# A change to a kernel

A Trainium2 kernel in Tile. Each change is traced through the code before it is run; then its result is given, and at the end why.

## The inputs

From the reference program:

~~~python
D_MODEL = 1024
BATCH = 1
SEQ = 2048
DEPTH = 1
D_MIX = D_MODEL
HEAD_DIM = 64
A_WIDTH = D_MIX // 4
A_BLOCKS = A_WIDTH // HEAD_DIM
A_BLOCK = HEAD_DIM
CONV_W = 4
LRU_C = 8.0
B_WIDTH = 3 * D_MIX // 8
B_HEADS = B_WIDTH // HEAD_DIM
B_DK = HEAD_DIM
B_DV = HEAD_DIM
B_FDIM = B_HEADS * B_DK
CHUNK = 64
C_WIDTH = D_MIX - A_WIDTH - B_WIDTH
C_HEADS = C_WIDTH // HEAD_DIM
C_HEAD = HEAD_DIM
C_LORA_W = 64
C_LORA_A = 64
C_LORA_G = 128
C_COLS = 3 * C_WIDTH + C_LORA_W + C_LORA_A + C_LORA_G
P_SIZES = (A_WIDTH, A_WIDTH, B_FDIM, B_FDIM, B_WIDTH, B_WIDTH, C_COLS)
P_WIDTH = 2 * A_WIDTH + 2 * B_FDIM + 2 * B_WIDTH + C_COLS
D_FF = -(-8 * D_MODEL // (3 * 256)) * 256
NORM_EPS = 1e-6
GN_EPS = 64e-5
kernel_name = 'hybrid_rglru_hgrn2_rwkv7_block'
_first_inputs = setup_inputs
_narrow_inputs = setup_inputs
~~~

The reference program's inputs, by name, type and shape:

~~~text
x: float32 [1, 2048, 1024]
c: float32 [1, 1024]
norm1_g: float32 [1, 1024]
norm2_g: float32 [1, 1024]
ada_w: float32 [1, 1024, 6144]
ada_b: float32 [1, 6144]
w_in: float32 [1, 1024, 3456]
conv_w: float32 [1, 4, 256]
conv_b: float32 [1, 256]
rg_w: float32 [1, 4, 64, 64]
rg_b: float32 [1, 256]
ig_w: float32 [1, 4, 64, 64]
ig_b: float32 [1, 256]
lru_lam: float32 [1, 256]
hgrn_lb: float32 [1, 384]
rwkv_mu: float32 [1, 1408]
rwkv_w0: float32 [1, 384]
rwkv_w_up: float32 [1, 64, 384]
rwkv_a0: float32 [1, 384]
rwkv_a_up: float32 [1, 64, 384]
rwkv_g_up: float32 [1, 128, 384]
rwkv_k_k: float32 [1, 384]
rwkv_k_a: float32 [1, 384]
rwkv_r_k: float32 [1, 6, 64]
rwkv_lnx_w: float32 [1, 384]
rwkv_lnx_b: float32 [1, 384]
mix_beta: float32 [1, 1024]
w_out: float32 [1, 1024, 1024]
ffn_w_gate: float32 [1, 1024, 2816]
ffn_w_up: float32 [1, 1024, 2816]
ffn_w_down: float32 [1, 2816, 1024]
final_g: float32 [1024]
~~~

## The kernel

This version passes the check below.

~~~python
from contextlib import contextmanager
from itertools import chain, islice, zip_longest
import numpy as np
import concourse.bass as bass
import concourse.tile as tile
from concourse import mybir
from concourse._compat import with_exitstack
F = mybir.dt.float32
R = mybir.dt.float32r
I8 = mybir.dt.int8
AF = mybir.ActivationFunctionType
OP = mybir.AluOpType
PSUM = bass.MemoryType.PSUM
T = 2048
D = 1024
FF = 2816
TB = 512
KC = D // 128
NB = T // TB
NF = FF // 128
NIN = 27
NCH = TB // 64
NG = TB // 128
EPS = 1e-6
GN_EPS = 64e-5
DEC = 0.6065306597126334
PCOLS = {}
IN_ORDER = (25, 26, 19, 16, 22, 7, 4, 10, 13, 0, 2, 20, 17, 23, 8, 5, 11, 14, 1, 3, 21, 18, 24, 9, 6, 12, 15)
def _param_cols():
    n = 0
    for name, k in (("c", 8), ("n1", 8), ("n2", 8), ("ada_b", 48), ("conv_w", 8), ("conv_b", 2), ("rg_b", 2),
                    ("ig_b", 2), ("lam", 2), ("lb", 3), ("mu", 11), ("w0", 3), ("a0", 3), ("k_k", 3), ("k_a", 3),
                    ("r_k", 3), ("lnx_w", 3), ("lnx_b", 3), ("beta", 8), ("final_g", 8)):
        PCOLS[name] = (n, n + k)
        n += k
    return n
NPAR = _param_cols()
@with_exitstack
def hybrid_kernel(ctx, tc, x, par, ada_w, w_in, rgw, igw, w_up, a_up, g_up, w_out,
                  w_gate, w_upf, w_down, cst, msk, out):
    nc = tc.nc
    V, A, G, PE, SP = nc.vector, nc.scalar, nc.gpsimd, nc.tensor, nc.sync
    cp = ctx.enter_context(tc.tile_pool(name="cp", bufs=1))
    dp = ctx.enter_context(tc.tile_pool(name="dp", bufs=1))
    mp = ctx.enter_context(tc.tile_pool(name="mp", bufs=1))
    pp = ctx.enter_context(tc.tile_pool(name="pp", bufs=1, space=PSUM))
    clock = {"load": 0, "feed": 1000000, "mix": 2000000, "dense": 3000000}
    levels = ["feed"]
    tc.cur_priority = clock["feed"]
    @contextmanager
    def level(name):
        clock[levels[-1]] = tc.cur_priority
        levels.append(name)
        tc.cur_priority = clock[name]
        yield
        clock[name] = tc.cur_priority
        levels.pop()
        tc.cur_priority = clock[levels[-1]]
    def act(o, i, f=AF.Copy, **k):
        return A.activation(o, i, f, **k)
    def stt(o, a, s, b, op0, op1):
        return V.scalar_tensor_tensor(o, a, s, b, op0=op0, op1=op1)
    def ts(o, a, s1, s2, op0, op1):
        return V.tensor_scalar(o, a, s1, s2, op0=op0, op1=op1)
    NBUF = {"tr": 10, "th": 8}
    def tile_of(tag, dt=F):
        return mp.tile([128, 520], dt, name=tag, bufs=NBUF[tag])
    def tr_():
        return tile_of("tr")[:, 0:TB]
    def tr65_():
        return tile_of("tr").rearrange("p (c t) -> p c t", t=65)
    def th_():
        return tile_of("th")[:, 0:TB]
    def bank(tag, bufs):
        return pp.tile([128, 512], F, name=tag, bufs=bufs)
    def pm_():
        return bank("pm", 2)
    def ph_():
        return bank("ph", 1)
    def xs_():
        return dp.tile([128, TB], F, name="xs", bufs=13)
    def parts_():
        return dp.tile([128, TB], R, name="hh", bufs=16), dp.tile([128, TB], R, name="hl", bufs=16)
    P = cp.tile([128, NPAR], F, name="P")
    SP.dma_start(P, par)
    def pc(name, i=0):
        a, b = PCOLS[name]
        assert a + i < b
        return P[:, a + i:a + i + 1]
    def pcs(name):
        a, b = PCOLS[name]
        return P[:, a:b]
    def raw_w(src):
        w = dp.tile([128, TB], F, name="wr", bufs=3)
        SP.dma_start(w[:, :src.shape[1]], src)
        return w
    cs = cp.tile([128, 8], F, name="cs")
    act(cs, pcs("c"), AF.Sigmoid)
    V.tensor_mul(cs, cs, pcs("c"))
    ab = PCOLS["ada_b"][0]
    Q = cp.tile([128, 80], F, name="Q")
    A1, B1 = Q[:, 64:72], Q[:, 72:80]
    aones = cp.tile([128, 128], R, name="aones")
    V.memset(aones.bitcast(F), 1.0)
    ones = cp.tile([128, 128], F, name="ones")
    V.memset(ones, 1.0)
    epsc = cp.tile([128, 3], F, name="epsc")
    V.memset(epsc[:, 0:1], EPS)
    V.memset(epsc[:, 1:2], GN_EPS)
    V.memset(epsc[:, 2:3], 1e-12)
    eps_n, eps_g, eps_k = epsc[:, 0:1], epsc[:, 1:2], epsc[:, 2:3]
    Q2 = cp.tile([128, 32], F, name="Q2")
    A2, B2, G1, G2 = Q2[:, 0:8], Q2[:, 8:16], Q2[:, 16:24], Q2[:, 24:32]
    ADA = {0: B1, 1: A1, 2: G1, 3: B2, 4: A2, 5: G2}
    def ada_tile(w, part, half, k):
        c = part * D + half * 512
        SP.dma_start(w, ada_w[k * 128:(k + 1) * 128, c:c + 512])
    def ada(part, half, tile, bank_, acc_, pe=()):
        h = slice(half * 4, half * 4 + 4)
        dst, o = ADA[part][:, h], ab + part * 8
        acc, p = None, None
        def product(w, x):
            for j in range(4):
                PE.matmul(p[:, j:j + 1], w[:, j * 128:(j + 1) * 128], x, start=(first and j == 0), stop=False,
                          skip_group_check=True)
        for k in range(KC):
            with level("feed"):
                w = tile()
                ada_tile(w, part, half, k)
                if k in pe:
                    first = p is None
                    p = p if p is not None else bank_()
                    product(w, cs[:, k:k + 1])
                elif acc is not None:
                    stt(acc, w, cs[:, k:k + 1], acc, OP.mult, OP.add)
                else:
                    acc = acc_()
                    ts(acc, w, cs[:, k:k + 1], None, OP.mult, OP.bypass)
            yield
        with level("feed"):
            first = p is None
            p = p if p is not None else bank_()
            product(acc, ones[:, 0:1])
            V.tensor_add(dst, p[:, 0:4], P[:, o:o + 8][:, h])
            if part in (1, 4):
                stt(dst, dst, 1.0, pcs("n1" if part == 1 else "n2")[:, h], OP.add, OP.mult)
    def ada_rest():
        for part in range(2, 6):
            for half in range(2):
                yield from ada(part, half, lambda: dp.tile([128, TB], F, name="wr", bufs=3), lambda: bank("pd", 3), xs_)
    def split(src, hi, lo):
        act(hi, src)
        G.tensor_sub(lo, src, hi.bitcast(F))
    def split_v(src, hi, lo):
        i = act(hi, src)
        V.tensor_sub(lo, src, hi.bitcast(F))
        return i
    def w_parts():
        return dp.tile([128, TB], R, name="wh", bufs=4), dp.tile([128, TB], R, name="wl", bufs=4)
    def load_w(src, fn):
        ws = []
        with level("load"):
            for c in range(0, src.shape[1], TB):
                n = min(TB, src.shape[1] - c)
                w = raw_w(src[:, c:c + n])
                hi, lo = w_parts()
                fn(w[:, :n], hi[:, :n], lo[:, :n])
                ws.append((hi, lo))
        return ws
    def project(h, *cols):
        ps = [bank("pd", 3) for ws in cols]
        tot = 3 * len(h)
        with level("dense"):
            for k, (hh, hl) in enumerate(h):
                c = slice((k % 4) * 128, (k % 4 + 1) * 128)
                for p, ws in zip(ps, cols):
                    wh, wl = ws[k // 4]
                    for n, (a, b) in enumerate(((wh, hh), (wh, hl), (wl, hh)), 3 * k):
                        PE.matmul(p, a[:, c], b, start=(n == 0), stop=(n == tot - 1))
        return ps
    def blocksum(src, p, tag):
        n = src.shape[1]
        hi = tile_of(tag, R)[:, 0:n]
        lo = tile_of(tag, R)[:, 0:n]
        p = p[:, 0:n]
        split_v(src, hi, lo)
        PE.matmul(p, bones, hi, start=True, stop=False)
        return p, PE.matmul(p, bones, lo, start=False, stop=True)
    def order(i, j):
        tc.add_manual_dep(i.ins, j.ins.name,
                          mybir.DependencyInfo(mybir.DependencyClass.NoSync, mybir.DependencyReason.DATA),
                          reason="order of issue")
    def rsqrt_of(r, p, scale, eps, table=None):
        p, mm = p
        if table is None:
            table = A.preload_act_table_set("natural_log")
            order(table, mm)
        order(act(r, p, AF.Ln, scale=scale, bias=eps), table)
        act(r, r, AF.Exp, scale=-0.5)
        return r
    def square_sum(s, t, k):
        s, last = s or (None, None)
        if last is not None:
            if s is None:
                s = last
            else:
                V.tensor_add(s, s, last)
        q = xs_()
        if k == KC - 1:
            V.tensor_mul(q, t, t)
        else:
            act(q, t, AF.Square)
        return s, q
    def rstd_of(s):
        s, last = s
        hi, lo = w_parts()
        table = A.preload_act_table_set("natural_log")
        order(table, split_v(s, hi, lo))
        p = bank("pd", 3)
        PE.matmul(p, aones, hi, start=True, stop=False)
        PE.matmul(p, aones, lo, start=False, stop=False)
        PE.matmul(p, ones, last, start=False, stop=True)
        r = dp.tile([128, TB], F, name="rstd", bufs=2)
        return rsqrt_of(r, (p, None), 1.0 / D, eps_n, table)
    def load_x(src, b, k):
        t = xs_()
        SP.dma_start(t, src[k, :, b * TB:(b + 1) * TB])
        return t
    def x_stats(bs, step):
        for b in bs:
            s = None
            for k in range(KC):
                with level("feed"):
                    s = square_sum(s, load_x(x, b, k), k)
                if k % step == step - 1:
                    yield
            with level("feed"):
                RS[b] = rstd_of(s)
    def make_h(xt, rs, gain, shift, table=None, ks=range(KC)):
        hs = []
        def low(k, t, hi, lo):
            stt(lo, t, shift[:, k:k + 1], hi.bitcast(F), OP.add, OP.subtract)
            hs.append((hi, lo))
        todo = []
        for k in ks:
            t = xs_()
            stt(t, xt(k), gain[:, k:k + 1], rs, OP.mult, OP.mult)
            hi, lo = parts_()
            i = act(hi, t, AF.Identity, bias=shift[:, k:k + 1])
            todo.append((k, t, hi, lo))
            if len(todo) > 2:
                low(*todo.pop(0))
        for a in todo:
            low(*a)
        if table is not None:
            order(A.preload_act_table_set(table), i)
        return hs
    def drain(it):
        for _ in it:
            pass
    RS = {}
    with level("feed"):
        xt, xsum = [], None
        first = zip_longest(*(ada(part, 0, tile, ph_, th_) for part, tile in ((1, tr_), (0, th_))))
        for k in range(KC):
            xt.append(load_x(x, 0, k))
            xsum = square_sum(xsum, xt[k], k)
            next(first)
        rs = rstd_of(xsum)
        drain(first)
        head = IN_ORDER[:2]
        W = {c: load_w(w_in[c], split_v) for c in head}
        h0 = make_h(lambda k: xt[k], rs, A1, B1, ks=range(4))
        drain(zip_longest(*(ada(part, 1, tile, ph_, th_, (0, 1)) for part, tile in ((1, tr_), (0, th_)))))
        h0 += make_h(lambda k: xt[k], rs, A1, B1, ks=range(4, KC))
    def norm1(b):
        with level("feed"):
            return make_h(lambda k: load_x(x, b, k), RS.pop(b), A1, B1)
    with level("mix"):
        C = mp.tile([128, 256 + 520], F, name="C")
        SP.dma_start(C, cst[:, 128:])
        ident = C[:, 0:128]
        gmask = C[:, 128:256]
        d0 = C[:, 256:776]
        M = mp.tile([128, 3, TB // 2], I8, name="M")
        for l in range(3):
            w = th_()[:, 0:TB // 2]
            SP.dma_start(w, msk[:, l * TB // 2:(l + 1) * TB // 2])
            V.tensor_copy(M[:, l, :], w)
        bones = cp.tile([128, 128], R, name="bones")
        w = th_()
        SP.dma_start(w[:, 0:128], cst[:, 0:128])
        V.tensor_copy(bones, w[:, 0:128])
        omu, nkk, oka, lb, olb = Q[:, 0:11], Q[:, 11:14], Q[:, 14:17], Q[:, 17:20], Q[:, 20:23]
        sp, nsp8, sp8 = Q[:, 24:26], Q[:, 26:28], Q[:, 28:30]
        s1, s2, s3 = Q[:, 32:35], Q[:, 35:38], Q[:, 38:41]
        ts(omu, pcs("mu"), -1.0, 1.0, OP.mult, OP.add)
        ts(nkk, pcs("k_k"), -1.0, None, OP.mult, OP.bypass)
        ts(oka, pcs("k_a"), -1.0, 1.0, OP.mult, OP.add)
        V.tensor_sub(s1, pcs("lb"), pcs("lb"))
        act(s1, s1, AF.Exp)
        V.reciprocal(s2, s1)
        V.tensor_mul(s1, s1, s2)
        V.tensor_sub(lb, s1, s1)
        ts(olb, lb, -1.0, 1.0, OP.mult, OP.add)
        act(s1[:, 0:2], pcs("lam"), AF.Abs)
        act(s1[:, 0:2], s1[:, 0:2], AF.Exp, scale=-1.0)
        ts(s2[:, 0:2], s1[:, 0:2], 1.0, None, OP.add, OP.bypass)
        act(s3[:, 0:2], s2[:, 0:2], AF.Ln)
        ts(s2[:, 0:2], s2[:, 0:2], -1.0, None, OP.add, OP.bypass)
        ts(sp, s2[:, 0:2], 0.0, None, OP.is_equal, OP.bypass)
        V.tensor_add(s2[:, 0:2], s2[:, 0:2], sp)
        V.tensor_add(s3[:, 0:2], s3[:, 0:2], sp)
        V.reciprocal(s2[:, 0:2], s2[:, 0:2])
        V.tensor_mul(s3[:, 0:2], s3[:, 0:2], s2[:, 0:2])
        V.tensor_mul(s3[:, 0:2], s3[:, 0:2], s1[:, 0:2])
        ts(s2[:, 0:2], pcs("lam"), -1.0, 0.0, OP.mult, OP.max)
        V.tensor_add(sp, s2[:, 0:2], s3[:, 0:2])
        ts(nsp8, sp, -8.0, None, OP.mult, OP.bypass)
        ts(sp8, sp, 8.0, None, OP.mult, OP.bypass)
        wau = mp.tile([128, 384], F, name="wau")
        SP.dma_start(wau[0:64], w_up)
        SP.dma_start(wau[64:128], a_up)
        gup = mp.tile([128, 384], F, name="gup")
        SP.dma_start(gup, g_up)
        rgt = mp.tile([128, 2, 128], F, name="rgt")
        igt = mp.tile([128, 2, 128], F, name="igt")
        for j in range(2):
            SP.dma_start(rgt[:, j, :], rgw[j])
            SP.dma_start(igt[:, j, :], igw[j])
    pcar = cp.tile([128, 11], F, name="pcar")
    V.memset(pcar, 0.0)
    Hc = cp.tile([128, 3, 64], F, name="Hc")
    V.memset(Hc, 0.0)
    pd = tc.dram_tile([NIN, 128, T], F, name="pd")
    yd = tc.dram_tile([KC, 128, T], F, name="yd")
    def load_p(t, c, b):
        A.dma_start(t, pd[c, :, b * TB:(b + 1) * TB])
        return t
    def shifted(b, i, t):
        p = tile_of("tr")
        V.tensor_copy(p[:, 7:8], pcar[:, i:i + 1])
        load_p(p[:, 8:520], 16 + i, b)
        V.tensor_copy(pcar[:, i:i + 1], p[:, 519:520])
        act(t, p[:, 8:520], AF.Copy, scale=omu[:, i:i + 1])
        stt(t, p[:, 7:519], pc("mu", i), t, OP.mult, OP.add)
        return t
    def lora(b):
        t1 = mp.tile([128, TB], F, name="l1", bufs=1)
        shifted(b, 9, t1)
        act(t1[0:64], t1[0:64], AF.Tanh)
        t2 = mp.tile([128, TB], F, name="l2", bufs=1)
        shifted(b, 10, t2)
        act(t2, t2, AF.Sigmoid)
        return t1, t2
    HD = ((slice(0, 64), slice(64, 128)), (slice(64, 128), slice(0, 64)))
    def c64(t):
        return t.rearrange("p (c t) -> p c t", t=64)
    def rwkv(b, pr, lr):
        cols = slice(pr * 128, (pr + 1) * 128)
        l1, l2 = lr
        k = shifted(b, 3 + pr, tr_())
        pz = pm_()
        PE.matmul(pz, wau[0:64, cols], l1[0:64], start=True, stop=True)
        sc = tr65_()
        V.memset(sc[:, :, 0:1], 0.0)
        act(sc[:, :, 1:65], c64(pz), AF.Sigmoid, bias=pc("w0", pr))
        pz = pm_()
        PE.matmul(pz, wau[64:128, cols], l1[64:128], start=True, stop=True)
        a = tr_()
        act(a, pz, AF.Sigmoid, bias=pc("a0", pr))
        cum = tr65_()
        V.tensor_tensor_scan(cum.rearrange("p c t -> p (c t)"), d0, sc.rearrange("p c t -> p (c t)"), 0.0,
                             op0=OP.mult, op1=OP.add)
        E = tr65_()
        act(E, cum, AF.Exp, scale=-DEC)
        Ei = tr_()
        act(c64(Ei), cum[:, :, 1:65], AF.Exp, scale=DEC)
        sq = tr_()
        act(sq, k, AF.Square, scale=pc("k_k", pr))
        rn = rsqrt_of(sq, blocksum(sq, pm_(), "tr"), 1.0, eps_k)
        kap = tr_()
        stt(kap, k, nkk[:, pr:pr + 1], rn, OP.mult, OP.mult)
        KG = mp.tile([128, 2, NCH, 128], F, name="KG", bufs=1)
        BK = mp.tile([128, NCH, 128], F, name="BK", bufs=1)
        GB = mp.tile([128, NCH, 128], F, name="GB", bufs=1)
        VS = mp.tile([128, 2, NCH, 64], F, name="VS", bufs=1)
        for e in range(2):
            s, o = HD[e]
            V.tensor_mul(KG[s, e, :, 0:64], c64(kap)[s], E[s, :, 0:64])
        stt(kap, kap, -1.0, a, OP.mult, OP.mult)
        for e in range(2):
            s, o = HD[e]
            V.tensor_mul(BK[s, :, e * 64:e * 64 + 64], c64(kap)[s], c64(Ei)[s])
        ts(a, a, pc("k_a", pr), oka[:, pr:pr + 1], OP.mult, OP.add)
        V.tensor_mul(k, k, a)
        for e in range(2):
            s, o = HD[e]
            V.tensor_mul(BK[s, :, 64 - e * 64:128 - e * 64], c64(k)[s], c64(Ei)[s])
        r = shifted(b, pr, tr_())
        for e in range(2):
            s, o = HD[e]
            V.tensor_mul(KG[s, e, :, 64:128], c64(r)[s], E[s, :, 1:65])
        we = mp.tile([128, NCH], F, name="we", bufs=2)
        V.tensor_copy(we, E[:, :, 64])
        stt(r, r, pc("r_k", pr), k, OP.mult, OP.mult)
        v = shifted(b, 6 + pr, tr_())
        pb, _ = blocksum(r, pm_(), "tr")
        p = pm_()
        for g in range(NG):
            PE.transpose(p[:, g * 128:(g + 1) * 128], v[:, g * 128:(g + 1) * 128], ident)
        mean = mp.tile([128, NG, 2], F, name="mean", bufs=2)
        p4 = p.rearrange("p (g e v) -> p g e v", e=2, v=64)
        V.tensor_reduce(mean, p4, axis=mybir.AxisListType.X, op=OP.add)
        for e in range(2):
            s, o = HD[e]
            for par in range(2):
                t = slice(par * 64, par * 64 + 64)
                stt(VS[o, e, par:NCH:2, :], mean[t, :, e:e + 1].to_broadcast([64, NG, 64]), -1.0 / 64, p4[t, :, e, :],
                    OP.mult, OP.add)
        bonus = v
        V.tensor_mul(bonus, v, pb)
        for q in range(0, NCH, 4):
            for e in range(2):
                s, o = HD[e]
                p = pm_()
                for c in range(q, q + 4):
                    PE.matmul(p[:, (c - q) * 128:(c - q + 1) * 128], BK[s, c, :], KG[s, e, c, :], start=True, stop=True)
                pv = p.rearrange("p (c t) -> p c t", t=128)
                V.tensor_mul(GB[s, q:q + 4, :], pv[s], gmask[s, None, :].to_broadcast([64, 4, 128]))
                V.tensor_mul(KG[o, e, q:q + 4, :], pv[o], gmask[o, None, :].to_broadcast([64, 4, 128]))
        for q in range(0, NCH, 4):
            p = pm_()
            for c in range(q, q + 4):
                PE.transpose(p[:, (c - q) * 128:(c - q + 1) * 128], BK[:, c, :], ident)
            act(BK[:, q:q + 4, :], p.rearrange("p (c t) -> p c t", t=128))
        nd = tc.dram_tile([4 * NCH, 32, 32], F, name=f"nd{b}_{pr}")
        for blk in range(4):
            b2 = blk % 2
            A.dma_start(nd[blk * NCH:(blk + 1) * NCH].rearrange("c j i -> j c i"),
                         GB[32 * blk:32 * blk + 32, :, 32 * b2:32 * b2 + 32])
        NL = mp.tile([128, 32, 32], F, name="NL", bufs=1)
        NX = mp.tile([128, 8, 32], F, name="NX", bufs=1)
        n4 = nd.rearrange("b (m g) i -> b m g i", g=4)
        for g in range(4):
            quarter = slice(32 * g, 32 * g + 32)
            A.dma_start(NL[quarter], nd)
            A.dma_start(NX[quarter], n4[:, :, g, :])
        for j in range(1, 31):
            m, n = (j + 3) // 4, 31 - j
            tmp = mp.tile([128, 72], F, name="ftmp", bufs=1)
            tv = tmp[:, :m * n].rearrange("p (c i) -> p c i", i=n)
            V.tensor_mul(tv, NX[:, 0:m, j:j + 1].to_broadcast([128, m, n]),
                         NL[:, j:j + 1, j + 1:32].to_broadcast([128, m, n]))
            V.tensor_add(NX[:, 0:m, j + 1:32], NX[:, 0:m, j + 1:32], tv)
        xd = tc.dram_tile([4 * NCH, 32, 32], F, name=f"xd{b}_{pr}")
        x4 = xd.rearrange("b (m g) i -> b m g i", g=4)
        for g in range(4):
            quarter = slice(32 * g, 32 * g + 32)
            V.memset(NX[quarter].rearrange("p m i -> p (m i)")[:, g:256:36], 1.0)
            A.dma_start(x4[:, :, g, :], NX[quarter])
        for blk in range(4):
            b2 = blk % 2
            A.dma_start(GB[32 * blk:32 * blk + 32, :, 32 * b2:32 * b2 + 32],
                         xd[blk * NCH:(blk + 1) * NCH].rearrange("c l i -> l c i"))
        XT = tr_().rearrange("p (two c t) -> p two c t", two=2, t=32)
        X1, TTt = XT[:, 0], XT[:, 1]
        for e in range(2):
            lo, up = slice(64 * e, 64 * e + 32), slice(64 * e + 32, 64 * e + 64)
            for c in range(NCH):
                V.transpose(X1[lo, c, :], GB[lo, c, 0:32])
            p = pm_()
            pv = p.rearrange("p (c t) -> p c t", t=64)
            for c in range(NCH):
                PE.matmul(pv[up, c, 0:32], GB[lo, c, 32:64], X1[lo, c, :], start=True, stop=True)
            V.tensor_copy(TTt[up], pv[up, :, 0:32])
            p = pm_()
            pv = p.rearrange("p (c t) -> p c t", t=64)
            for c in range(NCH):
                PE.matmul(pv[lo, c, 0:32], TTt[up, c, :], GB[up, c, 32:64], start=True, stop=True)
            V.tensor_copy(GB[lo, :, 32:64], pv[lo, :, 0:32])
        for e in range(2):
            s, o = HD[e]
            V.tensor_copy(VS[s, e, 0, :], Hc[s, pr, :])
        py = bank("py", 1)
        for c in range(NCH):
            pcn = pp.tile([128, 3, 64], F, name="pc", bufs=1)
            for e in range(2):
                s, o = HD[e]
                PE.matmul(pcn[s, 0, :], KG[:, e, c, 0:64], VS[:, e, c, :], start=True, stop=True)
            hw = mp.tile([128, 64], F, name="hw", bufs=2)
            w = we[:, c:c + 1]
            for e in range(2):
                s, o = HD[e]
                act(hw[s], VS[s, e, c, :], AF.Copy, scale=w[s])
            rs = mp.tile([128, 64], F, name="rs", bufs=2)
            V.tensor_copy(rs, pcn[:, 0, :])
            prev = None
            for e in range(2):
                s, o = HD[e]
                i1 = PE.matmul(pcn[s, 1, :], GB[s, c, 0:64], rs[s], start=True, stop=True)
                if prev is not None:
                    order(i1, prev)
                prev = PE.matmul(py[s, c * 64:c * 64 + 64], VS[:, e, c, :], KG[:, e, c, 64:128], start=(c == 0),
                                 stop=False, skip_group_check=True)
                order(prev, i1)
            V.tensor_copy(VS[0:64, 0, c, :], pcn[0:64, 1, :])
            V.tensor_copy(VS[64:128, 1, c, :], pcn[64:128, 1, :])
            last = None
            for e in range(2):
                s, o = HD[e]
                i1 = PE.matmul(py[s, c * 64:c * 64 + 64], VS[s, e, c, :], GB[s, c, 64:128], start=False, stop=True,
                               skip_group_check=True)
                i2 = PE.matmul(pcn[s, 2, :], BK[:, c, e * 64:e * 64 + 64], VS[:, e, c, :], start=True, stop=True)
                order(i2, i1)
                if last is not None:
                    order(i1, last)
                last = i2
            for e in range(2):
                s, o = HD[e]
                dst = VS[s, e, c + 1, :] if c + 1 < NCH else Hc[s, pr, :]
                stt(dst, pcn[s, 2, :], w[s], hw[s], OP.mult, OP.add)
        y = tr_()
        act(y, py)
        sq = tr_()
        act(sq, y, AF.Square)
        rn = rsqrt_of(sq, blocksum(sq, pm_(), "tr"), 1.0 / 64, eps_g)
        V.tensor_mul(y, y, rn)
        ts(y, y, pc("lnx_w", pr), pc("lnx_b", pr), OP.mult, OP.add)
        V.tensor_add(y, y, bonus)
        pg = pm_()
        PE.matmul(pg, gup[:, cols], l2, start=True, stop=True)
        stt(y, pg, pc("beta", 5 + pr), y, OP.mult, OP.mult)
        A.dma_start(yd[5 + pr, :, b * TB:(b + 1) * TB], y)
    Sc = cp.tile([128, 3, 64], F, name="Sc")
    V.memset(Sc, 0.0)
    def hgrn(b, pr):
        p = load_p(th_(), 7 + pr, b)
        f = th_()
        act(f, p, AF.Sigmoid)
        k = th_()
        act(k, p, AF.Sigmoid, scale=-1.0)
        ts(f, f, olb[:, pr:pr + 1], lb[:, pr:pr + 1], OP.mult, OP.add)
        ts(k, k, olb[:, pr:pr + 1], None, OP.mult, OP.bypass)
        p = load_p(th_(), 4 + pr, b)
        q = th_()
        stt(q, p, 0.125, f, OP.mult, OP.mult)
        qk = th_()
        stt(qk, p, 0.125, k, OP.mult, OP.mult)
        v = load_p(th_(), 10 + pr, b)
        pb, _ = blocksum(qk, ph_(), "th")
        od = qk
        V.tensor_mul(od, v, pb)
        pair = th_()[:, 0:TB // 2]
        VS = mp.tile([128, 2, NCH, 64], F, name="VS2", bufs=1)
        AQ = mp.tile([128, 2, NCH, 64], F, name="AQ", bufs=1)
        p = ph_()
        for g in range(NG):
            PE.transpose(p[:, g * 128:(g + 1) * 128], v[:, g * 128:(g + 1) * 128], ident)
        p4 = p.rearrange("p (g v) -> p g v", v=128)
        for e in range(2):
            s, o = HD[e]
            for par in range(2):
                act(VS[o, e, par:NCH:2, :], p4[par * 64:par * 64 + 64, :, e * 64:e * 64 + 64])
        dl = th_()
        dv, off = f, 0
        for l in range(6):
            w = 1 << l
            nb = TB // (2 * w)
            qv = q.rearrange("p (n two w) -> p n two w", two=2, w=w)
            kv = k.rearrange("p (n two w) -> p n two w", two=2, w=w)
            ev = dv.rearrange("p (n two) -> p n two", two=2)
            if l == 0:
                V.tensor_mul(pair, qv[:, :, 1, 0], kv[:, :, 0, 0])
                pb, _ = blocksum(pair, ph_(), "th")
                vv, ov = (a.rearrange("p (n two) -> p n two", two=2) for a in (v, od))
                V.tensor_mul(pair, vv[:, :, 0], pb)
                V.tensor_add(ov[:, :, 1], ov[:, :, 1], pair)
            elif l < 4:
                p = (ph_(),) * 2
                nc_ = 32 // w
                for c in range(NCH):
                    for e in range(2):
                        s, o = HD[e]
                        PE.matmul(p[e][o, c * 32:c * 32 + 32], k[s, c * 64:c * 64 + 64],
                                  qv[s, c * nc_:(c + 1) * nc_, 1, :], start=True, stop=True)
                for e in range(2):
                    s, o = HD[e]
                    if l == 1:
                        V.memset(AQ[o, e], 0.0)
                    A_ = AQ[o, e].rearrange("p c t -> p (c t)").rearrange("p (n two w) -> p n two w", two=2, w=w)
                    V.copy_predicated(A_[:, :, 1, :], M[o, l - 1, :].rearrange("p (n w) -> p n w", w=w),
                                      p[e][o, 0:TB // 2].rearrange("p (n w) -> p n w", w=w))
            else:
                p = (ph_(),) * 2
                for c in range(NCH):
                    for j in range(0, 64, 2 * w):
                        for e in range(2):
                            s, o = HD[e]
                            PE.matmul(p[e][o.start + j:o.start + j + w, c * w:c * w + w],
                                      k[s, c * 64 + j:c * 64 + j + w],
                                      q[s, c * 64 + j + w:c * 64 + j + 2 * w], start=True, stop=True)
                for e in range(2):
                    for j in range(0, 64, 2 * w):
                        o = slice(HD[e][1].start + j, HD[e][1].start + j + w)
                        V.tensor_copy(AQ[o, e, :, j + w:j + 2 * w],
                                      p[e][o, 0:NCH * w].rearrange("p (c t) -> p c t", t=w))
            V.tensor_mul(qv[:, :, 1, :], qv[:, :, 1, :], ev[:, :, 0:1].to_broadcast([128, nb, w]))
            V.tensor_mul(kv[:, :, 0, :], kv[:, :, 0, :], ev[:, :, 1:2].to_broadcast([128, nb, w]))
            nd = dl[:, off:off + nb]
            V.tensor_mul(nd, ev[:, :, 0], ev[:, :, 1])
            dv, off = nd, off + nb
        for e in range(2):
            s, o = HD[e]
            act(AQ[s, e], c64(q)[s])
        KT = c64(th_())
        p = ph_()
        for g in range(NG):
            PE.transpose(p[:, g * 128:(g + 1) * 128], k[:, g * 128:(g + 1) * 128], ident)
        p4 = p.rearrange("p (g v) -> p g v", v=128)
        for e in range(2):
            s, o = HD[e]
            for par in range(2):
                act(KT[o, par:NCH:2, :], p4[par * 64:par * 64 + 64, :, e * 64:e * 64 + 64])
        for e in range(2):
            s, o = HD[e]
            p = ph_()
            for c in range(NCH):
                PE.matmul(p[s, c * 64:c * 64 + 64], KT[o, c, :], VS[o, e, c, :], start=True, stop=True)
            V.tensor_copy(VS[s, e, 0, :], Sc[s, pr, :])
            for c in range(NCH):
                dst = VS[s, e, c + 1, :] if c + 1 < NCH else Sc[s, pr, :]
                stt(dst, VS[s, e, c, :], dv[s, c:c + 1], p[s, c * 64:c * 64 + 64], OP.mult, OP.add)
        po = ph_()
        for e in range(2):
            s, o = HD[e]
            for c in range(NCH):
                PE.matmul(po[s, c * 64:c * 64 + 64], VS[:, e, c, :], AQ[:, e, c, :], start=True, stop=True)
        V.tensor_add(od, od, po)
        sq = th_()
        act(sq, od, AF.Square)
        rn = rsqrt_of(sq, blocksum(sq, ph_(), "th"), 1.0 / 64, eps_n)
        V.tensor_mul(od, od, rn)
        p = load_p(th_(), 13 + pr, b)
        sg = th_()
        act(sg, p, AF.Sigmoid)
        V.tensor_mul(sg, p, sg)
        stt(od, od, pc("beta", 2 + pr), sg, OP.mult, OP.mult)
        A.dma_start(yd[2 + pr, :, b * TB:(b + 1) * TB], od)
    ccar = cp.tile([128, 2, 3], F, name="ccar")
    V.memset(ccar, 0.0)
    hcar = cp.tile([128, 2], F, name="hcar")
    V.memset(hcar, 0.0)
    def rglru(b, j):
        up = tile_of("th")
        V.tensor_copy(up[:, 5:8], ccar[:, j, :])
        load_p(up[:, 8:520], j, b)
        V.tensor_copy(ccar[:, j, :], up[:, 517:520])
        up = up[:, 5:520]
        u = th_()
        ts(u, up[:, 0:TB], pc("conv_w", j), pc("conv_b", j), OP.mult, OP.add)
        for i in range(1, 4):
            stt(u, up[:, i:i + TB], pc("conv_w", 2 * i + j), u, OP.mult, OP.add)
        p = ph_()
        PE.matmul(p, rgt[:, j, :], u, start=True, stop=True)
        r = th_()
        act(r, p, AF.Sigmoid, bias=pc("rg_b", j))
        p = ph_()
        PE.matmul(p, igt[:, j, :], u, start=True, stop=True)
        i_ = th_()
        act(i_, p, AF.Sigmoid, bias=pc("ig_b", j))
        V.tensor_mul(u, u, i_)
        th = i_
        act(th, r, AF.Tanh, scale=sp8[:, j:j + 1])
        a = th_()
        act(a, r, AF.Exp, scale=nsp8[:, j:j + 1])
        act(r, a, AF.Square)
        stt(th, r, 1.0, th, OP.add, OP.mult)
        act(th, th, AF.Sqrt)
        if b == 0:
            V.memset(th[:, 0:1], 1.0)
        V.tensor_mul(u, u, th)
        y = th_()
        V.tensor_tensor_scan(y, a, u, hcar[:, j:j + 1], op0=OP.mult, op1=OP.add)
        V.tensor_copy(hcar[:, j:j + 1], y[:, TB - 1:TB])
        p = load_p(th_(), 2 + j, b)
        g = th_()
        act(g, p, AF.Square)
        ts(g, g, 0.044715, 1.0, OP.mult, OP.add)
        V.tensor_mul(g, p, g)
        act(g, g, AF.Sigmoid, scale=1.5957691216057308)
        V.tensor_mul(g, p, g)
        V.tensor_mul(y, y, g)
        sq = th_()
        act(sq, y, AF.Square)
        rn = rsqrt_of(sq, blocksum(sq, ph_(), "th"), 1.0 / 64, eps_n)
        stt(y, y, pc("beta", j), rn, OP.mult, OP.mult)
        A.dma_start(yd[j, :, b * TB:(b + 1) * TB], y)
    def w_in_products(h, cols, side):
        n = 0
        while n < len(cols):
            cs_ = cols[n:n + 2] if n == 0 and len(h) == 1 else cols[n:n + 1]
            ws = [W.pop(c) if c in W else load_w(w_in[c], split_v) for c in cs_]
            for i, b in enumerate(h):
                for j, (c, p) in enumerate(zip(cs_, project(h[b], *ws))):
                    with level("feed"):
                        t = xs_()
                        if (n + i + j) % 2:
                            act(t, p)
                        else:
                            V.tensor_copy(t, p)
                        SP.dma_start(pd[c, :, b * TB:(b + 1) * TB], t)
                    next(side, None)
            n += len(cs_)
    def mixers(b):
        with level("mix"):
            lr = lora(b)
            rwkv(b, 0, lr)
            hgrn(b, 0)
            rglru(b, 0)
            rwkv(b, 1, lr)
            hgrn(b, 1)
            rglru(b, 1)
            rwkv(b, 2, lr)
            hgrn(b, 2)
    def load_y(b):
        ys = []
        for k in range(KC):
            t = load_x(yd, b, k)
            y = parts_()
            split(t, *y)
            ys.append(y)
        return ys
    def w_out_products(b, ys, before):
        x1, s = [], None
        for d in range(KC):
            ws = load_w(w_out[d], split_v)
            t = load_x(x, b, d)
            p, = project(ys, ws)
            stt(t, p, G1[:, d:d + 1], t, OP.mult, OP.add)
            if d == 0:
                before()
            s = square_sum(s, t, d)
            x1.append(t)
        return x1, rstd_of(s)
    def ffn_up(h, f):
        if f:
            p, = project(h, load_w(w_gate[f], split_v))
        else:
            p, pu = project(h, load_w(w_gate[f], split_v), load_w(w_upf[f], split_v))
        t = xs_()
        act(t, p, AF.Silu)
        if f:
            pu, = project(h, load_w(w_upf[f], split_v))
        V.tensor_mul(t, pu, t)
        g = parts_()
        split(t, *g)
        return g
    def ffn(b, x1, rs):
        h = make_h(lambda k: x1[k], rs, A2, B2, "silu_and_others")
        gs, s, ys = [], None, None
        for f0 in range(0, NF, 4):
            n = min(4, NF - f0)
            while len(gs) < min(f0 + n + (2 if f0 + n + 2 >= NF else 1), NF):
                gs.append(ffn_up(h, len(gs)))
            if len(gs) == NF and ys is None and b + 1 < NB:
                ys = load_y(b + 1)
            for d in range(KC):
                p, = project(gs[f0:f0 + n], load_w(w_down[d][:, f0 * 128:(f0 + n) * 128], split_v))
                stt(x1[d], p, G2[:, d:d + 1], x1[d], OP.mult, OP.add)
                if f0 + n == NF:
                    s = square_sum(s, x1[d], d)
        def final_norm():
            rs = rstd_of(s)
            for d in range(KC):
                with level("dense"):
                    stt(x1[d], x1[d], pc("final_g", d), rs, OP.mult, OP.mult)
                    SP.dma_start(out[d, :, b * TB:(b + 1) * TB], x1[d])
        return ys, final_norm
    side = ada_rest()
    NT = 4
    for b0 in range(0, NB, 2):
        h = {b0: norm1(b0) if b0 else h0}
        if b0 + 1 < NB:
            nh = 8 if b0 == 0 else 3
            head, rest = IN_ORDER[:nh], IN_ORDER[nh:-NT]
            ahead = x_stats([b0 + 1] if b0 == 0 else [], 2)
            w_in_products(h, head, chain(ahead, side))
            drain(ahead)
            h1 = {b0 + 1: norm1(b0 + 1)}
            w_in_products(h1, head, side)
            h.update(h1)
            ahead = x_stats(range(b0 + 2, min(b0 + 4, NB)), 1)
            w_in_products(h, rest, chain(islice(side, 16), ahead, side))
            drain(ahead)
            w_in_products({b0: h[b0]}, IN_ORDER[-NT:], side)
            w_in_products(h1, IN_ORDER[-NT:], side)
        else:
            w_in_products(h, IN_ORDER, side)
    drain(side)
    mixers(0)
    with level("feed"):
        ys, before = load_y(0), lambda: None
    for b in range(NB):
        if b + 1 < NB:
            mixers(b + 1)
        with level("feed"):
            ys, before = ffn(b, *w_out_products(b, ys, before))
    before()
def _arrays(inputs):
    f = {k: np.asarray(v) for k, v in inputs.items()}
    cols = {"c": f["c"], "n1": f["norm1_g"], "n2": f["norm2_g"], "ada_b": f["ada_b"], "conv_w": f["conv_w"],
            "conv_b": f["conv_b"], "rg_b": f["rg_b"], "ig_b": f["ig_b"], "lam": f["lru_lam"], "lb": f["hgrn_lb"],
            "mu": f["rwkv_mu"], "w0": f["rwkv_w0"], "a0": f["rwkv_a0"], "k_k": f["rwkv_k_k"], "k_a": f["rwkv_k_a"],
            "r_k": f["rwkv_r_k"], "lnx_w": f["rwkv_lnx_w"], "lnx_b": f["rwkv_lnx_b"], "beta": f["mix_beta"],
            "final_g": f["final_g"]}
    par = np.concatenate([cols[n].reshape(-1, 128) for n in PCOLS], axis=0).T
    def chunks(w):
        k, n = w.shape
        return w.reshape(k // 128, 128, n // 128, 128).transpose(2, 1, 0, 3).reshape(n // 128, 128, k)
    def diag(w):
        o = np.zeros((2, 128, 128), w.dtype)
        for j in range(2):
            o[j, :64, :64] = w[2 * j]
            o[j, 64:, 64:] = w[2 * j + 1]
        return o
    cst = np.zeros((128, 384 + 520), np.float32)
    i = np.arange(128)
    same = (i[:, None] // 64 == i[None, :] // 64).astype(np.float32)
    cst[:, 128:256] = np.eye(128)
    cst[:, 0:128] = same
    s, t = (i % 64)[:, None], np.arange(64)[None, :]
    cst[:, 256:320] = s < t
    cst[:, 320:384] = s <= t
    cst[:, 384:] = (np.arange(520) % 65 != 0)[None, :]
    msk = []
    for l in range(1, 4):
        m = ((s < t) & (((s ^ t) >> l) == 1)).reshape(128, 64 >> (l + 1), 2, 1 << l)[:, :, 1, :].reshape(128, 1, 32)
        msk.append(np.tile(m, (1, NCH, 1)).reshape(128, TB // 2))
    msk = np.concatenate(msk, axis=1).astype(np.float32)
    a = {"x": f["x"][0].T.reshape(KC, 128, T), "par": par, "ada_w": f["ada_w"][0],
         "w_in": chunks(f["w_in"][0]), "rgw": diag(f["rg_w"][0]), "igw": diag(f["ig_w"][0]),
         "w_up": f["rwkv_w_up"][0], "a_up": f["rwkv_a_up"][0], "g_up": f["rwkv_g_up"][0], "w_out": chunks(f["w_out"][0]),
         "w_gate": chunks(f["ffn_w_gate"][0]), "w_upf": chunks(f["ffn_w_up"][0]), "w_down": chunks(f["ffn_w_down"][0]),
         "cst": cst, "msk": msk}
    return {k: np.ascontiguousarray(v) for k, v in a.items()}
def kernel(**inputs):
    import concourse.bacc as bacc
    from concourse.bass_utils import run_bass_kernel_spmd
    nc = bacc.Bacc("TRN2", target_bir_lowering=False, num_devices=1)
    arrays = {f"in_{k}": v for k, v in _arrays(inputs).items()}
    args = [nc.dram_tensor(k, v.shape, mybir.dt.from_np(v.dtype), kind="ExternalInput").ap()
            for k, v in arrays.items()]
    args.append(nc.dram_tensor("out", (KC, 128, T), F, kind="ExternalOutput").ap())
    with tile.TileContext(nc) as tc:
        hybrid_kernel(tc, *args)
    r = run_bass_kernel_spmd(nc, [arrays], core_ids=[0])
    return np.ascontiguousarray(r.results[0]["out"].reshape(D, T).T).reshape(1, T, D)
~~~

## The check

Each version is built for the chip and then run in the instruction-level simulator with its race detector on. The run must end, and the outputs must be finite and agree with the reference within bounds. A version can fail by a data race, a semaphore race, a deadlock, NaN or inf, wrong values, a read of memory that it has not written, or a refusal by the build. The simulator fills memory that was never written with NaN and refuses most reads of bytes that still belong to an earlier tile. Tile gives a tile its slot at its first write; tiles of one tag take their slots in the order in which the code first writes them, while other ready work may be reordered; a deadlock over slots is found when the kernel is built. The race detector takes semaphore waits and drains, with what follows from them, as order. Queue order serves between TensorE's matmuls and transposes, except in the row-tile case below; on another engine it does not order a compute instruction's write after an earlier compute instruction's read, whatever the distance. It also counts as data races, when nothing orders them, two engines on one PSUM bank and 32-partition quadrant, reads included; two matmuls from different row tiles of one tiling mode into one bank and quadrant; and two Pool instructions in which different Q7 cores both read or both write the same 16 partitions, the cores being counted from each operand's start partition. A wait on an engine's compute instruction covers its earlier compute instructions. Most reads of SBUF or PSUM bytes last written under another tensor's name are refused, padding included.

## Change 1, to the kernel above

~~~diff
--- before.py
+++ after.py
@@ -92,8 +92,18 @@
         return P[:, a:b]
     def raw_w(src):
         w = dp.tile([128, TB], F, name="wr", bufs=3)
-        SP.dma_start(w[:, :src.shape[1]], src)
+        i = SP.dma_start(w[:, :src.shape[1]], src)
+        if w_after:
+            order(i, w_after.pop())
         return w
+    w_after, marked = [], []
+    def mark(*i):
+        marked.extend(i)
+        return marked[-1:]
+    def order(i, j):
+        tc.add_manual_dep(i.ins, j.ins.name,
+                          mybir.DependencyInfo(mybir.DependencyClass.NoSync, mybir.DependencyReason.DATA),
+                          reason="order of issue")
     cs = cp.tile([128, 8], F, name="cs")
     act(cs, pcs("c"), AF.Sigmoid)
     V.tensor_mul(cs, cs, pcs("c"))
@@ -114,7 +124,8 @@
     ADA = {0: B1, 1: A1, 2: G1, 3: B2, 4: A2, 5: G2}
     def ada_tile(w, part, half, k):
         c = part * D + half * 512
-        SP.dma_start(w, ada_w[k * 128:(k + 1) * 128, c:c + 512])
+        mark(SP.dma_start(w, ada_w[k * 128:(k + 1) * 128, c:c + 512]))
+        return w
     def ada(part, half, tile, bank_, acc_, pe=()):
         h = slice(half * 4, half * 4 + 4)
         dst, o = ADA[part][:, h], ab + part * 8
@@ -125,8 +136,7 @@
                           skip_group_check=True)
         for k in range(KC):
             with level("feed"):
-                w = tile()
-                ada_tile(w, part, half, k)
+                w = tile(k)
                 if k in pe:
                     first = p is None
                     p = p if p is not None else bank_()
@@ -147,7 +157,8 @@
     def ada_rest():
         for part in range(2, 6):
             for half in range(2):
-                yield from ada(part, half, lambda: dp.tile([128, TB], F, name="wr", bufs=3), lambda: bank("pd", 3), xs_)
+                yield from ada(part, half, lambda k: ada_tile(dp.tile([128, TB], F, name="wr", bufs=3), part, half, k),
+                               lambda: bank("pd", 3), xs_)
     def split(src, hi, lo):
         act(hi, src)
         G.tensor_sub(lo, src, hi.bitcast(F))
@@ -186,10 +197,6 @@
         split_v(src, hi, lo)
         PE.matmul(p, bones, hi, start=True, stop=False)
         return p, PE.matmul(p, bones, lo, start=False, stop=True)
-    def order(i, j):
-        tc.add_manual_dep(i.ins, j.ins.name,
-                          mybir.DependencyInfo(mybir.DependencyClass.NoSync, mybir.DependencyReason.DATA),
-                          reason="order of issue")
     def rsqrt_of(r, p, scale, eps, table=None):
         p, mm = p
         if table is None:
@@ -198,22 +205,22 @@
         order(act(r, p, AF.Ln, scale=scale, bias=eps), table)
         act(r, r, AF.Exp, scale=-0.5)
         return r
-    def square_sum(s, t, k):
+    def square_sum(s, t, k, tile=None):
         s, last = s or (None, None)
         if last is not None:
             if s is None:
                 s = last
             else:
-                V.tensor_add(s, s, last)
-        q = xs_()
+                (G if tile else V).tensor_add(s, s, last)
+        q = (tile or xs_)()
         if k == KC - 1:
             V.tensor_mul(q, t, t)
         else:
             act(q, t, AF.Square)
         return s, q
-    def rstd_of(s):
+    def rstd_of(s, parts=None):
         s, last = s
-        hi, lo = w_parts()
+        hi, lo = (parts or w_parts)()
         table = A.preload_act_table_set("natural_log")
         order(table, split_v(s, hi, lo))
         p = bank("pd", 3)
@@ -222,29 +229,33 @@
         PE.matmul(p, ones, last, start=False, stop=True)
         r = dp.tile([128, TB], F, name="rstd", bufs=2)
         return rsqrt_of(r, (p, None), 1.0 / D, eps_n, table)
-    def load_x(src, b, k):
-        t = xs_()
-        SP.dma_start(t, src[k, :, b * TB:(b + 1) * TB])
+    def load_x(src, b, k, tile=None):
+        t = (tile or xs_)()
+        mark(SP.dma_start(t, src[k, :, b * TB:(b + 1) * TB]))
         return t
-    def x_stats(bs, step):
+    def x_stats(bs, step, xtile=None, qtile=None, parts=None):
         for b in bs:
             s = None
             for k in range(KC):
                 with level("feed"):
-                    s = square_sum(s, load_x(x, b, k), k)
+                    t = load_x(x, b, k, xtile)
+                    if xtile is not None:
+                        X[b, k] = t
+                    s = square_sum(s, t, k, qtile)
                 if k % step == step - 1:
                     yield
             with level("feed"):
-                RS[b] = rstd_of(s)
-    def make_h(xt, rs, gain, shift, table=None, ks=range(KC)):
+                RS[b] = rstd_of(s, parts)
+    def make_h(xt, rs, gain, shift, table=None, ks=range(KC), over=True):
         hs = []
         def low(k, t, hi, lo):
             stt(lo, t, shift[:, k:k + 1], hi.bitcast(F), OP.add, OP.subtract)
             hs.append((hi, lo))
         todo = []
         for k in ks:
-            t = xs_()
-            stt(t, xt(k), gain[:, k:k + 1], rs, OP.mult, OP.mult)
+            x_ = xt(k)
+            t = x_ if over else xs_()
+            stt(t, x_, gain[:, k:k + 1], rs, OP.mult, OP.mult)
             hi, lo = parts_()
             i = act(hi, t, AF.Identity, bias=shift[:, k:k + 1])
             todo.append((k, t, hi, lo))
@@ -258,24 +269,36 @@
     def drain(it):
         for _ in it:
             pass
-    RS = {}
+    RS, X = {}, {}
     with level("feed"):
-        xt, xsum = [], None
-        first = zip_longest(*(ada(part, 0, tile, ph_, th_) for part, tile in ((1, tr_), (0, th_))))
+        xsum = None
+        xt = [load_x(x, 0, k) for k in range(KC)]
+        w_after[:] = mark()
+        tiles = {}
         for k in range(KC):
-            xt.append(load_x(x, 0, k))
+            for part, tile in ((1, tr_), (0, th_)):
+                tiles[part, 0, k] = ada_tile(tile(), part, 0, k)
+        for k in range(KC):
+            for part, tag in ((1, "hh"), (0, "hl")):
+                tiles[part, 1, k] = ada_tile(dp.tile([128, TB], F, name=tag, bufs=16), part, 1, k)
+        for k in range(KC):
             xsum = square_sum(xsum, xt[k], k)
-            next(first)
         rs = rstd_of(xsum)
-        drain(first)
+        def shift_and_scale(half, pe):
+            drain(zip_longest(*(ada(part, half, lambda k, part=part: tiles[part, half, k], pm_, xs_, pe)
+                                for part in (1, 0))))
+        shift_and_scale(0, (0,2,4))
         head = IN_ORDER[:2]
         W = {c: load_w(w_in[c], split_v) for c in head}
+        w_after[:] = mark()
         h0 = make_h(lambda k: xt[k], rs, A1, B1, ks=range(4))
-        drain(zip_longest(*(ada(part, 1, tile, ph_, th_, (0, 1)) for part, tile in ((1, tr_), (0, th_)))))
+        ahead = x_stats([1], 8, tr_, th_, lambda: (tile_of("th", R)[:, 0:TB], tile_of("th", R)[:, 0:TB]))
+        next(ahead)
+        shift_and_scale(1, (0,1))
         h0 += make_h(lambda k: xt[k], rs, A1, B1, ks=range(4, KC))
     def norm1(b):
         with level("feed"):
-            return make_h(lambda k: load_x(x, b, k), RS.pop(b), A1, B1)
+            return make_h(lambda k: X.pop((b, k), None) or load_x(x, b, k), RS.pop(b), A1, B1)
     with level("mix"):
         C = mp.tile([128, 256 + 520], F, name="C")
         SP.dma_start(C, cst[:, 128:])
@@ -731,15 +754,15 @@
             split(t, *y)
             ys.append(y)
         return ys
-    def w_out_products(b, ys, before):
+    def x1_tile(d):
+        return xs_() if d < 4 else dp.tile([128, TB], F, name="hh" if d < 6 else "hl", bufs=16)
+    def w_out_products(b, ys):
         x1, s = [], None
         for d in range(KC):
             ws = load_w(w_out[d], split_v)
-            t = load_x(x, b, d)
+            t = load_x(x, b, d, lambda: x1_tile(d))
             p, = project(ys, ws)
             stt(t, p, G1[:, d:d + 1], t, OP.mult, OP.add)
-            if d == 0:
-                before()
             s = square_sum(s, t, d)
             x1.append(t)
         return x1, rstd_of(s)
@@ -756,15 +779,20 @@
         g = parts_()
         split(t, *g)
         return g
-    def ffn(b, x1, rs):
-        h = make_h(lambda k: x1[k], rs, A2, B2, "silu_and_others")
-        gs, s, ys = [], None, None
-        for f0 in range(0, NF, 4):
-            n = min(4, NF - f0)
+    CHUNKS = (4, 4, 4, 4, 4, 2)
+    def ffn(b, x1, rs, before):
+        h = make_h(lambda k: x1[k], rs, A2, B2, "silu_and_others", over=False)
+        gs, s, ys, after = [], None, None, None
+        for i, n in enumerate(CHUNKS):
+            f0 = sum(CHUNKS[:i])
             while len(gs) < min(f0 + n + (2 if f0 + n + 2 >= NF else 1), NF):
                 gs.append(ffn_up(h, len(gs)))
+                if len(gs) == 1:
+                    before()
             if len(gs) == NF and ys is None and b + 1 < NB:
                 ys = load_y(b + 1)
+            if f0 + n == NF and ys is not None:
+                after = w_out_products(b + 1, ys)
             for d in range(KC):
                 p, = project(gs[f0:f0 + n], load_w(w_down[d][:, f0 * 128:(f0 + n) * 128], split_v))
                 stt(x1[d], p, G2[:, d:d + 1], x1[d], OP.mult, OP.add)
@@ -776,16 +804,16 @@
                 with level("dense"):
                     stt(x1[d], x1[d], pc("final_g", d), rs, OP.mult, OP.mult)
                     SP.dma_start(out[d, :, b * TB:(b + 1) * TB], x1[d])
-        return ys, final_norm
+        return after, final_norm
     side = ada_rest()
     NT = 4
     for b0 in range(0, NB, 2):
-        h = {b0: norm1(b0) if b0 else h0}
-        if b0 + 1 < NB:
-            nh = 8 if b0 == 0 else 3
+        h = {b0: h0}
+        if True:
+            nh = 4 if b0 == 0 else 4
             head, rest = IN_ORDER[:nh], IN_ORDER[nh:-NT]
-            ahead = x_stats([b0 + 1] if b0 == 0 else [], 2)
-            w_in_products(h, head, chain(ahead, side))
+            ahead = ahead if b0 == 0 else iter(())
+            w_in_products(h, head, ahead)
             drain(ahead)
             h1 = {b0 + 1: norm1(b0 + 1)}
             w_in_products(h1, head, side)
@@ -794,18 +822,20 @@
             w_in_products(h, rest, chain(islice(side, 16), ahead, side))
             drain(ahead)
             w_in_products({b0: h[b0]}, IN_ORDER[-NT:], side)
+            if b0 + 2 < NB:
+                h0 = norm1(b0 + 2)
+            if b0 + 2 >= NB:
+                drain(side)
+                mixers(0)
+                with level("feed"):
+                    after = w_out_products(0, load_y(0))
             w_in_products(h1, IN_ORDER[-NT:], side)
-        else:
-            w_in_products(h, IN_ORDER, side)
-    drain(side)
-    mixers(0)
-    with level("feed"):
-        ys, before = load_y(0), lambda: None
+    before = lambda: None
     for b in range(NB):
         if b + 1 < NB:
             mixers(b + 1)
         with level("feed"):
-            ys, before = ffn(b, *w_out_products(b, ys, before))
+            after, before = ffn(b, *after, before)
     before()
 def _arrays(inputs):
     f = {k: np.asarray(v) for k, v in inputs.items()}
~~~

### Trace

1. The hunks, in order.
 - `raw_w` gives one DMA an `order` edge taken from `w_after`; `mark` records loads and `order` moves up.
 - `ada_tile` marks and returns `w`; `ada` calls `tile(k)`; `ada_rest` passes a lambda on tag "wr".
 - `square_sum`, `rstd_of`, `load_x` and `x_stats` take optional tile makers (tags tr, th), and the add moves to `G` when one is given.
 - `make_h` gains `over`, which writes the scaled x in place.
 - The head preloads 16 ada tiles in tr/th and 16 in hh/hl, with banks on "pm" and accumulators in xs. `x_stats([1], ...)` keeps block 1's x in tr.
 - `x1_tile` puts x1 tiles 0-3 in xs, 4-5 in hh and 6-7 in hl.
 - `ffn` calls `before` after its first `ffn_up` and runs the next block's `w_out_products` before its last down products.
 - In the main loop, `norm1(2)`, `mixers(0)` and `w_out_products(0, load_y(0))` move ahead of the last `w_in_products(h1, ...)`.

2. The order edges. `w_after[:] = mark()` copies at most one entry, `marked[-1:]`. The first edge puts the first weight load behind the last x load. The second puts a later weight load behind the last ada load. Both ends are SP DMAs, and the later one in code follows the earlier one, so the edges make no cycle. `raw_w` is not called before `w_after` exists.

3. `ada` with `pe=(0,2,4)`. At k=0 `first` is true, so `start` is set on column j=0 only and clears the bank's bits; columns 1-3 then overwrite. At k=1 `acc` is created by `ts`. At k=2 and k=4 `first` is false, so the matmuls accumulate. The tail product adds `acc`. Two generators take two "pm" banks, and `bufs` is 2. The flags match the Trainium skill's account of the has_written bits: one `first_mm`, then additions.

4. Does the head run out of slots?
 - xs: 8 `xt`, then s and last make 10. After `rstd_of`, two accumulators again make 10 of 13.
 - tr: 8 ada tiles, consumed by `shift_and_scale(0, ...)` before the 8 x tiles of block 1; there are 10 slots.
 - th: 8 ada tiles consumed likewise, then s, last and the two split parts.
 - hh: 8 ada tiles plus 4 parts make 12, and after half 1 is consumed `h0` holds 8. hl is the same.
 All of these fit.

5. Operands of the new Pool add: `(G if tile else V).tensor_add(s, s, last)` has three SBUF operands in th, all starting at partition 0, so the cores keep to their own partitions. The skill's ban on PSUM for GpSimd is not touched.

6. In-place `make_h`: `stt(t, x_, gain, rs)` with `t = x_`. `xt[k]` was read by `square_sum` earlier in code on the same tile, so the write is tracked after it. In `ffn`, where x1 is needed again, `over=False` keeps a separate tile.

7. rstd and the side work. The second step of `ahead` makes `RS[1]` during the head products, and `drain(ahead)` runs before `norm1(1)`. `RS[2]` and `RS[3]` are both complete before `norm1(2)`. At most two rstd tiles are live. `drain(side)` precedes the first use of `G1`.

8. hh through the main loop. With b0=0, h0 (8) and h1 (8) fill 16. `norm1(2)` comes after the last use of `h[0]`, so blocks 1 and 2 hold 16. With b0=2, blocks 2 and 3 hold 16. The call `w_in_products({b0: h[b0]}, IN_ORDER[-NT:], side)` is block 2's last use, which leaves h1 (block 3) with 8 hh and 8 hl.

9. Next comes `after = w_out_products(0, load_y(0))`, with block 3's parts still needed by the later `w_in_products(h1, IN_ORDER[-NT:], side)`. `load_y(0)` takes 8 hh and 8 hl from block 2's slots: 8 + 8 = 16 in each tag, all full. Does x1 then find a slot?
 - d=0..3: `x1_tile` gives xs and these run. Each bank p is read by `stt(t, p, G1, t)` and freed.
 - d=4: `dp.tile(..., name="hh", bufs=16)` is the 17th live tile. Its load needs a `ys` tile or an h1 tile to be released.
 - d=5 needs the 18th hh; d=6 and d=7 need the 17th and 18th hl.

10. Can a `ys` tile be released first? Each `ys` pair is read by `project(ys, ws)` for every d, so release follows the d=7 product. That product writes a "pd" bank, of which there are 3. p4 can be filled without x1_4, but it is freed only by `stt(t, p, G1[:, d:d + 1], t, ...)`, which reads the loaded x1_4. p5 waits in the same way on x1_5, and p6 on x1_6. With p4, p5 and p6 held, p7 has no bank, so the d=7 product never starts and no `ys` tile is freed.

11. Can an h1 tile be released first? Its last readers are the final four column products. Each writes a "pd" tile that the code first writes after p7 and after the `rstd_of` bank of `w_out_products`. Tiles of one tag are first written in code order, so these products cannot overtake p7. The "wh"/"wl" tiles of those columns also come later than those of d=7.
 The cycle closes: x1_4 waits for hh; hh waits for the d=7 product or for block 3's products; both wait for pd; pd waits for x1_4.

12. Could another hh tile be free? Block 2's tiles are already reused by `ys`, and the ada tiles are long gone. The count stays 8 + 8 + 2 = 18 against 16. Reordering of ready work does not help, because none of the instructions in the cycle is ready.

13. The later calls inside `ffn`, for comparison. When `ys` is loaded, live hh tiles are gs 16-21 (6), `ys` (8) and x1 (2), 16 in all. At `after = w_out_products(...)` there are gs 20-21 (2), `ys` (8), old x1 (2) and new x1 (2), 14 in all. These fit. The shortage belongs to the first call alone, where block 3's h is still held.

14. Weighing. No operand-legality, read-before-write or race fault appeared in the changed lines. The slot cycle over "hh"/"hl" and "pd" is independent of schedule, and it is met when the build allocates slots, before anything runs. The forecast is a deadlock found at build.

Verdict before the run: it deadlocks (chance of passing: 6 in 100).

### Result

The version deadlocked.

~~~text
DeadlockException: Deadlock detected!
Tile hh_7255 (needed by I-7256, InstDMACopy from kernel.py::234) is waiting for a slot of tag 'hh' (without tag= or offset=, a tile's tag is its name) of pool 'dp' (bufs=16); all of that tag's slots are held by hh_2865, hh_2871, hh_2877, hh_2884, hh_2891, hh_2898, hh_2905, hh_2912, hh_7027, hh_7033, hh_7039, hh_7045, hh_7051, hh_7057, hh_7063, hh_7069.
Tile hl_7341 (needed by I-7342, InstDMACopy from kernel.py::234) is waiting for a slot of tag 'hl' (without tag= or offset=, a tile's tag is its name) of pool 'dp' (bufs=16); all of that tag's slots are held by hl_2866, hl_2872, hl_2878, hl_2885, hl_2892, hl_2899, hl_2906, hl_2913, hl_7028, hl_7034, hl_7040, hl_7046, hl_7052, hl_7058, hl_7064, hl_7070.
Tile wr_7445 (needed by I-7446, InstDMACopy from kernel.py::95) is waiting for a slot of tag 'wr' (without tag= or offset=, a tile's tag is its name) of pool 'dp' (bufs=3); all of that tag's slots are held by wr_7427, wr_7433, wr_7439.
Tile pd_7386 (needed by I-7387, InstMatmult from kernel.py::190) is waiting for a slot of tag 'pd' (without tag= or offset=, a tile's tag is its name) of pool 'pp' (bufs=3); all of that tag's slots are held by pd_7257, pd_7300, pd_7343.
If the tiles on a line above must be live at the same time, raise bufs= for their tag or give some of them another tag.
  line 885, in kernel: with tile.TileContext(nc) as tc:
~~~

## Trying a fix

Steps 9 to 11 found it: hh_7255 and hl_7341 wait behind block 3's h (2865-2913) and ys (7027-7070), while pd_7257, pd_7300 and pd_7343 hold "pd". The repair must free h1 before x1 needs hh, so w_out_products(0) follows the last w_in_products(h1).

~~~diff
--- before.py
+++ after.py
@@ -829,6 +829,8 @@
                 mixers(0)
                 with level("feed"):
-                    after = w_out_products(0, load_y(0))
+                    ys = load_y(0)
             w_in_products(h1, IN_ORDER[-NT:], side)
+    with level("feed"):
+        after = w_out_products(0, ys)
     before = lambda: None
     for b in range(NB):
~~~

Block 3's last products now take their "pd" banks before p0 to p7, so its 8 hh and 8 hl tiles are released without x1. Then ys and x1 need 8 + 2 per tag. Later peaks are 6 + 8 + 2 = 16 in hh and 4 + 2 + 4 + 3 = 13 in xs, both exactly full. The remaining risk is a second fault in the reordered FFN, which the build never finished; the counts make it unlikely. Chance of passing: 86 in 100.

The patched version passed the check.

The run confirms that the slot cycle is gone and that the later FFN calls build and agree with the reference; it was not run on a chip. The patch cures the fault: block 3's parts can be released before x1 asks for their slots. The "must" before the run was too strong: the message also offers a larger `bufs=` or another tag. It gives up one part of the change, block 0's `w_out_products` ahead of block 3's last four columns; `mixers(0)` and `load_y(0)` stay ahead. The "exactly full" counts agree with the code, but a pass does not measure them.

## Why change 1 failed

The rule comes from the check's text: a tile takes its slot at its first write, and tiles of one tag do so in code order. A release that depends on later-written tiles of a full tag therefore cannot come first.

Before the change, `w_out_products` followed every `w_in_products` call, so `h1` had no later reader, and x1 lived in "xs", apart from the parts in "hh" and "hl".

On a chip. The build stops while the instructions are being ordered, so no program exists and nothing reaches a chip.

The trace in hindsight. Steps 8 to 11 decided it, and the message bears them out. The result also agrees with step 12: the message shows every "hh" slot held by block 3's parts or by `ys`. The patched version gives step 13 its test: the later calls inside `ffn` build and run with x1 still in "hh" and "hl", so the shortage did belong to the first call. The trace named no second fault, and the passing run showed none.

To carry over. When a change moves a call earlier and draws its new tiles from a shared tag, count that tag's live tiles at the new place, including operands whose last readers now come later. Then check whether each release needs a slot of any tag, such as a PSUM bank, that is held by, or queued behind, work that waits for the same tag.
